# Overlapping the V projection, modulation matmuls and first attention score steps with the layer-0 QK pipeline, with re-planned PSUM rings and scratch

A Trainium2 kernel in raw Bass for eight cores, reviewed for correctness before it was run.

## The reference

~~~python
import math
import jax, jax.numpy as jnp
from jax import lax
import numpy as np
D_MODEL = 1024
BATCH = 16
SEQ = 256
DEPTH = 2
DEC_BATCH = 8
DEC_SEQ = 1024
PAST_LEN = 512
GRID_W = 64
N_MIXERS = 2
N_ATTN_LAYERS = (DEPTH + 1) // 2
N_RET_LAYERS = DEPTH // 2
N_HEADS = 8
N_KV_HEADS = 2
HEAD_DIM = D_MODEL // N_HEADS
GROUP = N_HEADS // N_KV_HEADS
ROPE_BASE = 10000.0
Q_BLOCK = 128
RET_HEADS = 4
RET_DK = D_MODEL // RET_HEADS
RET_DV = D_MODEL // RET_HEADS
RET_CHUNK = 128
D_FF = 4 * D_MODEL
EPS = 1e-6
kernel_name = 'hybrid_flow_gqa_retention_prefix_step'
def rms_norm(x, g):
    x32 = x.astype(jnp.float32)
    y = x32 * lax.rsqrt(jnp.mean(x32 * x32, axis=-1, keepdims=True) + EPS)
    return (y * g.astype(jnp.float32)).astype(x.dtype)
def adaln_params(cond, w, b):
    m = (jax.nn.silu(cond) @ w + b)[:, None, :]
    return jnp.split(m, 6, axis=-1)
def modulate(h, shift, scale):
    return h * (1.0 + scale) + shift
def axial_rope(x):
    n, d = x.shape[1], x.shape[-1]
    quarter = d // 4
    n_rows = n // GRID_W
    rows = jnp.broadcast_to(jnp.arange(n_rows)[:, None], (n_rows, GRID_W)).reshape(-1)
    cols = jnp.broadcast_to(jnp.arange(GRID_W)[None, :], (n_rows, GRID_W)).reshape(-1)
    freqs = ROPE_BASE ** (-jnp.arange(quarter, dtype=jnp.float32) / quarter)
    ang = jnp.stack([rows.astype(jnp.float32)[:, None] * freqs,
                     cols.astype(jnp.float32)[:, None] * freqs], axis=1)
    cos = jnp.cos(ang)[None, :, None]
    sin = jnp.sin(ang)[None, :, None]
    xs = x.astype(jnp.float32).reshape(x.shape[:-1] + (2, 2, quarter))
    x1 = xs[..., 0, :]
    x2 = xs[..., 1, :]
    out = jnp.stack([x1 * cos - x2 * sin, x2 * cos + x1 * sin], axis=-2)
    return out.reshape(x.shape).astype(x.dtype)
def attn_qkv(h, w_qkv, q_norm, k_norm, use_rope):
    b, n, _ = h.shape
    qkv = h @ w_qkv
    nq = N_HEADS * HEAD_DIM
    nk = N_KV_HEADS * HEAD_DIM
    q = qkv[..., :nq].reshape(b, n, N_HEADS, HEAD_DIM)
    k = qkv[..., nq:nq + nk].reshape(b, n, N_KV_HEADS, HEAD_DIM)
    v = qkv[..., nq + nk:].reshape(b, n, N_KV_HEADS, HEAD_DIM)
    q = rms_norm(q, q_norm)
    k = rms_norm(k, k_norm)
    if use_rope:
        q = axial_rope(q)
        k = axial_rope(k)
    return q, k, v
def block_attention(q, k, v):
    b, nq = q.shape[:2]
    nb = nq // Q_BLOCK
    qb = q.reshape(b, nb, Q_BLOCK, N_KV_HEADS, GROUP, HEAD_DIM).transpose(1, 0, 2, 3, 4, 5)
    scale = HEAD_DIM ** -0.5
    k32 = k.astype(jnp.float32)
    v32 = v.astype(jnp.float32)
    def one_block(qi):
        s = jnp.einsum('bqkgd,bskd->bkgqs', qi.astype(jnp.float32), k32) * scale
        p = jax.nn.softmax(s, axis=-1)
        return jnp.einsum('bkgqs,bskd->bqkgd', p, v32).astype(q.dtype)
    o = lax.map(one_block, qb)
    return o.transpose(1, 0, 2, 3, 4, 5).reshape(b, nq, N_HEADS * HEAD_DIM)
def retention_chunkwise(q, k, v, log_gamma, s0, strict):
    b, h, n, dk = q.shape
    dv = v.shape[-1]
    nc = n // RET_CHUNK
    idx = jnp.arange(RET_CHUNK, dtype=jnp.float32)
    diff = idx[:, None] - idx[None, :]
    mask = (diff > 0) if strict else (diff >= 0)
    lg = log_gamma.astype(jnp.float32)
    decay_mask = jnp.where(mask[None], jnp.exp(lg[:, None, None] * jnp.where(mask, diff, 0.0)[None]), 0.0)
    q_decay = jnp.exp(lg[:, None] * (idx + 1.0)[None])
    k_decay = jnp.exp(lg[:, None] * (RET_CHUNK - 1.0 - idx)[None])
    chunk_decay = jnp.exp(lg * RET_CHUNK)
    def to_chunks(x):
        return x.astype(jnp.float32).reshape(b, h, nc, RET_CHUNK, x.shape[-1]).transpose(2, 0, 1, 3, 4)
    def step(s, inp):
        qc, kc, vc = inp
        scores = jnp.einsum('bhid,bhjd->bhij', qc, kc) * decay_mask[None]
        intra = jnp.einsum('bhij,bhjv->bhiv', scores, vc)
        inter = jnp.einsum('bhid,bhdv->bhiv', qc, s) * q_decay[None, :, :, None]
        s_new = s * chunk_decay[None, :, None, None] + jnp.einsum(
            'bhjd,bhjv->bhdv', kc * k_decay[None, :, :, None], vc)
        return s_new, intra + inter
    s_fin, o = lax.scan(step, s0.astype(jnp.float32), (to_chunks(q), to_chunks(k), to_chunks(v)))
    o = o.transpose(1, 2, 0, 3, 4).reshape(b, h, n, dv)
    return o, s_fin
def retention_mixer(h, w_qkvg, decay_logit, gn_w, w_o, s0_fwd, s0_bwd, use_rope):
    b, n, _ = h.shape
    proj = h @ w_qkvg
    dk_tot = RET_HEADS * RET_DK
    dv_tot = RET_HEADS * RET_DV
    q = proj[..., :dk_tot].reshape(b, n, RET_HEADS, RET_DK)
    k = proj[..., dk_tot:2 * dk_tot].reshape(b, n, RET_HEADS, RET_DK)
    v = proj[..., 2 * dk_tot:2 * dk_tot + dv_tot].reshape(b, n, RET_HEADS, RET_DV)
    g = proj[..., 2 * dk_tot + dv_tot:]
    if use_rope:
        q = axial_rope(q)
        k = axial_rope(k)
    q = q * (RET_DK ** -0.5)
    q = q.transpose(0, 2, 1, 3)
    k = k.transpose(0, 2, 1, 3)
    v = v.transpose(0, 2, 1, 3)
    log_gamma = jax.nn.log_sigmoid(decay_logit.astype(jnp.float32))
    o_f, s_f = retention_chunkwise(q, k, v, log_gamma[0], s0_fwd, False)
    o_b, s_b = retention_chunkwise(jnp.flip(q, 2), jnp.flip(k, 2), jnp.flip(v, 2),
                                   log_gamma[1], s0_bwd, True)
    o = o_f + jnp.flip(o_b, 2)
    mu = jnp.mean(o, axis=-1, keepdims=True)
    var = jnp.mean(jnp.square(o - mu), axis=-1, keepdims=True)
    o = (o - mu) * lax.rsqrt(var + EPS)
    o = o.transpose(0, 2, 1, 3).reshape(b, n, dv_tot) * gn_w.astype(jnp.float32)
    out = (jax.nn.silu(g) * o.astype(h.dtype)) @ w_o
    return out, s_f, s_b
def sq_relu_mlp(h, w1, w2):
    return jnp.square(jax.nn.relu(h @ w1)) @ w2
def setup_inputs(seed: int = 0) -> dict:
    key = jax.random.key(seed)
    ks = jax.random.split(key, 24)
    f32 = jnp.float32
    D = D_MODEL
    qkv_w = (N_HEADS + 2 * N_KV_HEADS) * HEAD_DIM
    ret_w = 2 * RET_HEADS * RET_DK + 2 * RET_HEADS * RET_DV
    gamma = 1.0 - 2.0 ** (-5.0 - jnp.arange(RET_HEADS, dtype=f32))
    base_logit = jnp.log(gamma) - jnp.log1p(-gamma)
    return {
        'x_prompt': jax.random.normal(ks[0], (BATCH, SEQ, D), f32),
        'x_sample': jax.random.normal(ks[1], (DEC_BATCH, DEC_SEQ, D), f32),
        'cache_k': jax.random.normal(ks[2], (DEC_BATCH, N_ATTN_LAYERS, PAST_LEN, N_KV_HEADS, HEAD_DIM), f32),
        'cache_v': jax.random.normal(ks[3], (DEC_BATCH, N_ATTN_LAYERS, PAST_LEN, N_KV_HEADS, HEAD_DIM), f32),
        'state_ret': 2.0 * jax.random.normal(ks[4], (DEC_BATCH, N_RET_LAYERS, 2, RET_HEADS, RET_DK, RET_DV), f32),
        'c': jax.random.normal(ks[5], (DEC_BATCH, D), f32),
        'c_ctx': jax.random.normal(ks[6], (D,), f32),
        'w_mod': 0.5 * D ** -0.5 * jax.random.normal(ks[7], (DEPTH, D, 6 * D), f32),
        'b_mod': 0.02 * jax.random.normal(ks[8], (DEPTH, 6 * D), f32),
        'norm_g': 1.0 + 0.02 * jax.random.normal(ks[9], (DEPTH, 2, D), f32),
        'attn_w_qkv': D ** -0.5 * jax.random.normal(ks[10], (N_ATTN_LAYERS, D, qkv_w), f32),
        'attn_q_norm': 1.0 + 0.02 * jax.random.normal(ks[11], (N_ATTN_LAYERS, HEAD_DIM), f32),
        'attn_k_norm': 1.0 + 0.02 * jax.random.normal(ks[12], (N_ATTN_LAYERS, HEAD_DIM), f32),
        'attn_w_o': D ** -0.5 * jax.random.normal(ks[13], (N_ATTN_LAYERS, N_HEADS * HEAD_DIM, D), f32),
        'ret_w_qkvg': D ** -0.5 * jax.random.normal(ks[14], (N_RET_LAYERS, D, ret_w), f32),
        'ret_decay_logit': base_logit[None, None, :] + 0.1 * jax.random.normal(ks[15], (N_RET_LAYERS, 2, RET_HEADS), f32),
        'ret_gn_w': 1.0 + 0.02 * jax.random.normal(ks[16], (N_RET_LAYERS, RET_HEADS * RET_DV), f32),
        'ret_w_o': (RET_HEADS * RET_DV) ** -0.5 * jax.random.normal(ks[17], (N_RET_LAYERS, RET_HEADS * RET_DV, D), f32),
        'mlp_w1': D ** -0.5 * jax.random.normal(ks[18], (DEPTH, D, D_FF), f32),
        'mlp_w2': D_FF ** -0.5 * jax.random.normal(ks[19], (DEPTH, D_FF, D), f32),
        'final_norm_g': 1.0 + 0.02 * jax.random.normal(ks[20], (D,), f32),
    }
def reference(x_prompt, x_sample, cache_k, cache_v, state_ret, c, c_ctx,
              w_mod, b_mod, norm_g, attn_w_qkv, attn_q_norm, attn_k_norm, attn_w_o,
              ret_w_qkvg, ret_decay_logit, ret_gn_w, ret_w_o, mlp_w1, mlp_w2, final_norm_g):
    xp = x_prompt
    xs = x_sample
    new_k, new_v, new_s = [], [], []
    for i in range(DEPTH):
        mc = adaln_params(c_ctx[None, :], w_mod[i], b_mod[i])
        ms = adaln_params(c, w_mod[i], b_mod[i])
        hp = modulate(rms_norm(xp, norm_g[i, 0]), mc[0], mc[1])
        hs = modulate(rms_norm(xs, norm_g[i, 0]), ms[0], ms[1])
        j = i // N_MIXERS
        if i % N_MIXERS == 0:
            qp, kp, vp = attn_qkv(hp, attn_w_qkv[j], attn_q_norm[j], attn_k_norm[j], False)
            op = block_attention(qp, kp, vp) @ attn_w_o[j]
            new_k.append(kp)
            new_v.append(vp)
            qs, ks_, vs = attn_qkv(hs, attn_w_qkv[j], attn_q_norm[j], attn_k_norm[j], True)
            k_all = jnp.concatenate([cache_k[:, j].astype(ks_.dtype), ks_], axis=1)
            v_all = jnp.concatenate([cache_v[:, j].astype(vs.dtype), vs], axis=1)
            os_ = block_attention(qs, k_all, v_all) @ attn_w_o[j]
        else:
            zero = jnp.zeros((xp.shape[0], RET_HEADS, RET_DK, RET_DV), jnp.float32)
            op, sf, sb = retention_mixer(hp, ret_w_qkvg[j], ret_decay_logit[j], ret_gn_w[j], ret_w_o[j],
                                         zero, zero, False)
            new_s.append(jnp.stack([sf, sb], axis=1))
            os_, _, _ = retention_mixer(hs, ret_w_qkvg[j], ret_decay_logit[j], ret_gn_w[j], ret_w_o[j],
                                        state_ret[:, j, 0], state_ret[:, j, 1], True)
        xp = xp + mc[2] * op
        xs = xs + ms[2] * os_
        hp = modulate(rms_norm(xp, norm_g[i, 1]), mc[3], mc[4])
        hs = modulate(rms_norm(xs, norm_g[i, 1]), ms[3], ms[4])
        xp = xp + mc[5] * sq_relu_mlp(hp, mlp_w1[i], mlp_w2[i])
        xs = xs + ms[5] * sq_relu_mlp(hs, mlp_w1[i], mlp_w2[i])
    y_prompt = rms_norm(xp, final_norm_g)
    y_sample = rms_norm(xs, final_norm_g)
    new_cache_k = jnp.stack(new_k, axis=1)
    new_cache_v = jnp.stack(new_v, axis=1)
    new_state_ret = jnp.stack(new_s, axis=1)
    return (y_prompt, y_sample, new_cache_k, new_cache_v, new_state_ret)
~~~

## The kernel before

This version passed the check below.

Parts that the change does not touch are left out, as marked.

~~~python
import numpy as np
import concourse.bass as bass
import concourse.mybir as mybir
from concourse.bass_utils import run_bass_kernel_spmd
F32 = mybir.dt.float32
BF16 = mybir.dt.bfloat16
I32 = mybir.dt.int32
AF = mybir.ActivationFunctionType
ALU = mybir.AluOpType
NCORES = 8
D = 1024
NT = 1536
EPS = 1e-6
NSLOT = 4
SAME_ENGINE_SYNC = True
class Buf:
    __slots__ = ("name", "w", "r", "sem", "nd", "excl")
    def __init__(self, name, sem=None):
        self.name = name
        self.excl = False
        self.w = None
        self.r = []
        self.sem = sem
        self.nd = 0
class Eng:
    def __init__(self, name, eng, sem, is_pe=False):
        self.name = name
        self.eng = eng
# ... lines 29 to 33 left out
class Sched:
# ... lines 35 to 40 left out
    def add_engine(self, name, eng, is_pe=False):
        sem = self.nc.alloc_semaphore(name=f"sem_{name}")
# ... lines 43 to 46 left out
    def dma_buf(self, name):
        sem = self.nc.alloc_semaphore(name=f"dsem_{name}")
        self.sems["d:" + name] = sem
        return Buf(name, sem="d:" + name)
    def _wait(self, e, deps):
# ... lines 52 to 57 left out
        for k, v in best.items():
            if e.seen.get(k, 0) < v:
                e.eng.wait_ge(self.sems[k], v)
                e.seen[k] = v
    @staticmethod
    def _deps(reads, writes):
        deps = []
        for b in reads:
# ... lines 66 to 73 left out
        return deps
    def op(self, ename, fn, reads=(), writes=(), inc=True):
        e = self.engs[ename]
        self._wait(e, self._deps(reads, writes))
        ins = fn()
        tok = (e.name, e.count + 1)
# ... lines 80 to 91 left out
        return ins
    def dma(self, qname, out, in_, reads=(), writes=(), chan=None, arena=True):
        e = self.engs[qname]
        self._wait(e, self._deps(reads, writes))
        cb = chan if chan is not None else (list(writes) + list(reads))[0]
        assert cb.sem is not None, cb.name
# ... lines 98 to 142 left out
def run_pipeline(items, offsets):
# ... lines 144 to 153 left out
    return out
def pipeline_steps(items, offsets):
    out = []
    n = len(items)
# ... lines 158 to 167 left out
def build(nsteps=None, dbg=False):
    nc = bass.Bass("TRN2", target_bir_lowering=False)
    S = Sched(nc)
# ... lines 171 to 175 left out
    def din(name, shape):
        return nc.dram_tensor(name, shape, F32, kind="ExternalInput").ap()
    def dout(name, shape):
        return nc.dram_tensor(name, shape, F32, kind="ExternalOutput").ap()
# ... lines 180 to 193 left out
    xT = nc.alloc_sbuf_tensor("xT", [128, 3, 8, 512], F32)
    hT = nc.alloc_sbuf_tensor("hT", [128, 8, NT], BF16)
    wsl = nc.alloc_sbuf_tensor("wsl", [128, NSLOT, 4096], BF16)
    sqr = nc.alloc_sbuf_tensor("sqr", [128, 4, 512], BF16)
    rsr = nc.alloc_sbuf_tensor("rsr", [128, 4, 512], F32)
    tmr = nc.alloc_sbuf_tensor("tmr", [128, 3, 512], F32)
    identf = nc.alloc_sbuf_tensor("identf", [128, 128], F32)
    identb = nc.alloc_sbuf_tensor("identb", [128, 128], BF16)
    onesb = nc.alloc_sbuf_tensor("onesb", [128, 128], BF16)
    PTb = nc.alloc_sbuf_tensor("PTb", [128, 128], BF16)
    modT = nc.alloc_sbuf_tensor("modT", [128, 2, 48, 2], F32)
    cst = nc.alloc_sbuf_tensor("cst_sb", [128, 170], F32)
# ... lines 206 to 212 left out
    gsT = nc.alloc_sbuf_tensor("gsT", [128, 2, 2, 8, 2], F32)
    scT = nc.alloc_sbuf_tensor("scT", [128, 8, 2], BF16)
    Lt = nc.alloc_sbuf_tensor("Lt", [128, 8], F32)
    nLt = nc.alloc_sbuf_tensor("nLt", [128, 8], F32)
    dk = nc.alloc_sbuf_tensor("dk", [128, 2, 2, 4], F32)
    bB = nc.alloc_sbuf_tensor("bB", [128, 4], F32)
    mhalf = nc.alloc_sbuf_tensor("mhalf", [128, 2], F32)
    ln16 = nc.alloc_sbuf_tensor("ln16", [128, 1], F32)
    cdt = nc.alloc_sbuf_tensor("cdt", [128, 8], F32)
    maskt = nc.alloc_sbuf_tensor("maskt", [128, 4, 384], F32)
    smallt = nc.alloc_sbuf_tensor("smallt", [128, 4, 24], F32)
    ARENA_BYTES = 74 * 1024
    arena = nc.alloc_sbuf_tensor("arena", [128, ARENA_BYTES // 2], BF16)
    ps = nc.alloc_psum_tensor("ps", [128, 8, 512], F32)
# ... lines 227 to 241 left out
    AR = Arena()
# ... lines 243 to 260 left out
    slot_bufs = [S.dma_buf(f"slot{i}") for i in range(NSLOT)]
    def mm(out, lhsT, rhs, start, stop, r, w, inc=True):
        return S.op("pe", lambda: nc.tensor.matmul(out, lhsT, rhs, start=start, stop=stop), r, w, inc)
    def tr(out, in_, ident, r, w, inc=True):
        return S.op("pe", lambda: nc.tensor.transpose(out, in_, ident), r, w, inc)
    def act(out, in_, func, r, w, bias=None, scale=None):
# ... lines 267 to 271 left out
        return S.op("act", lambda: nc.scalar.activation(out=out, in_=in_, func=func, **kw), r, w)
    def tt(out, in0, in1, op, r, w, eng="dve"):
        e = nc.vector if eng == "dve" else nc.gpsimd
        return S.op(eng, lambda: e.tensor_tensor(out=out, in0=in0, in1=in1, op=op), r, w)
    def ts(out, in0, s1, s2, op0, op1, r, w, eng="dve"):
        e = nc.vector if eng == "dve" else nc.gpsimd
        if op1 is None:
            return S.op(eng, lambda: e.tensor_scalar(out=out, in0=in0, scalar1=s1, scalar2=None, op0=op0), r, w)
        return S.op(eng, lambda: e.tensor_scalar(out=out, in0=in0, scalar1=s1, scalar2=s2, op0=op0, op1=op1), r, w)
    def stt(out, in0, scalar, in1, op0, op1, r, w):
        return S.op("dve", lambda: nc.vector.scalar_tensor_tensor(out=out, in0=in0, scalar=scalar, in1=in1, op0=op0, op1=op1), r, w)
    def cp(eng, out, in_, r, w):
        if eng == "act":
            return act(out, in_, AF.Copy, r, w)
        e = nc.vector if eng == "dve" else nc.gpsimd
        return S.op(eng, lambda: e.tensor_copy(out, in_), r, w)
    ev_flip = [0]
    def evac(out, in_, r, w):
        ev_flip[0] ^= 1
        return cp("act" if ev_flip[0] else "dve", out, in_, r, w)
# ... lines 292 to 301 left out
    def prefetch():
        while stream_pos[0] < min(len(stream), hold[0]) and len(free_slots) > reserve[0]:
# ... lines 304 to 309 left out
            stream_pos[0] += 1
    def ensure(blk):
        prefetch()
        assert blk.slot is not None, blk.idx
    def release(blk):
        free_slots.append(blk.slot)
        prefetch()
    def v8(flat):
        return flat.rearrange("p (k n) -> p k n", k=8)
    def wblk(src):
# ... lines 320 to 339 left out
    def setup_ret_pieces():
# ... lines 341 to 344 left out
        def pA():
# ... lines 346 to 348 left out
            act(Lt[:], Lt[:], AF.Ln, [b_L], [b_L])
            ts(nLt[:], Lt[:], -1.0, None, ALU.mult, None, [b_L], [b_L])
            ts(bB[:], Lt[:, 4:8], -257.0, -2.772588722239781, ALU.mult, ALU.add, [b_L], [b_L])
            for par in range(2):
                act(dk[:, 0, par, :], Lt[:, 0:4], AF.Exp, [b_L, b_rc], [b_ret], scale=nef[:, par:par + 1])
                act(dk[:, 1, par, :], Lt[:, 4:8], AF.Exp, [b_L, b_rc], [b_ret], scale=neb[:, par:par + 1])
            act(cdt[:], Lt[:], AF.Exp, [b_L], [b_ret], scale=-256.0)
        def pM(h):
            def g():
                e = f(4352 + h * 1536, 384)
                ts(e, dneg, Lt[:, 4 + h:5 + h], None, ALU.mult, None, [b_L, b_rc], [b_e[h]])
                stt(e, dpos, Lt[:, h:h + 1], e, ALU.mult, ALU.add, [b_L, b_rc, b_e[h]], [b_e[h]])
                act(maskt[:, h, :], e, AF.Exp, [b_e[h], b_id], [b_ret] + b_early, bias=ln16[:, 0:1], scale=-1.0)
            return g
        return [pA, pM(0), pM(1), pM(2), pM(3)]
    def x_dma(t):
        def f():
            S.dma("sp", xT[:, t], d_xT[:, t], writes=[b_xT[kc][t] for kc in range(8)], chan=b_xd[t],
                  arena=False)
        return f
    tiny_q = []
    def drain():
        while tiny_q:
            tiny_q.pop(0)()
    def mod_blk(l, hb, bank=None, spread=False):
        blk = wblk(d_wmod[l, hb])
        def emit():
            ensure(blk)
            sv = v8(wsl[:, blk.slot, :])
            bk = 7 if spread else (bank_ring.next() if bank is None else bank)
            ops = []
            for oc in range(4):
                for kc in range(8):
                    ops.append(lambda oc=oc, kc=kc: mm(ps[:, bk, oc * 2:oc * 2 + 2], sv[:, kc, oc * 128:(oc + 1) * 128], scT[:, kc, :],
                                                       kc == 0, kc == 7, [blk.buf, b_const], [b_ps[bk]], inc=(kc == 7)))
            def fin():
                w = hb // 2
                c0 = hb * 4
                pv = ps[:, bk, 0:8].rearrange("p (c n) -> p c n", n=2)
                for n in range(2):
                    tt(modT[:, l, c0:c0 + 4, n], pv[:, :, n], bmodt[:, l, c0:c0 + 4], ALU.add, [b_ps[bk], b_const], [b_mod[l][w]])
                release(blk)
                if hb in (3, 9):
                    wn = 0 if hb == 3 else 1
                    wsc = 1 if hb == 3 else 4
                    for n in range(2):
                        stt(gsT[:, l, wn, :, n], modT[:, l, wsc * 8:wsc * 8 + 8, n], 1.0, ngt[:, l, wn, :], ALU.add, ALU.mult,
                            [b_mod[l][wsc], b_const], [b_gs[l][wn]])
            if spread:
                tiny_q.extend(ops)
                tiny_q.append(fin)
            else:
                for o_ in ops:
# ... lines 402 to 407 left out
    def tm_any():
        u = tm_ring.next()
        return tmr[:, u, :], b_tm[u]
    def tile_norm(l, wn, t, sqv=None, c0=0, w=512):
        n = 1 if t < 2 else 0
        wsh = 0 if wn == 0 else 3
        sl = slice(t * 512 + c0, t * 512 + c0 + w)
        cs = slice(c0, c0 + w)
        ru = t + 1
        sqs = {}
        def sq(kc):
            def f():
                sqs[kc] = (hT[:, kc, sl], b_hT[kc][t]) if sqv is None else sqv()
                act(sqs[kc][0], xT[:, t, kc, cs], AF.Square, [b_xT[kc][t]], [sqs[kc][1]])
            return f
        def ones():
            bk = bank_ring.next()
            for kc in range(8):
                mm(ps[:, bk, 0:w], onesb[:], sqs[kc][0], kc == 0, kc == 7, [sqs[kc][1], b_id], [b_ps[bk]], inc=(kc == 7))
            act(rsr[:, ru, cs], ps[:, bk, 0:w], AF.Ln, [b_ps[bk], b_id], [b_rs[ru]], bias=epsb[:, 0:1], scale=1.0 / D)
            act(rsr[:, ru, cs], rsr[:, ru, cs], AF.Exp, [b_rs[ru]], [b_rs[ru]], scale=-0.5)
        def xm(kcs):
            def f():
                for kc in kcs:
                    u = tm_ring.next()
                    tt(tmr[:, u, :], xT[:, t, kc, cs], rsr[:, ru, cs], ALU.mult, [b_xT[kc][t], b_rs[ru]], [b_tm[u]], eng=("pool" if kc % 2 else "dve"))
                    g_ = gsT[:, l, wn, kc, n:n + 1]; sh = modT[:, l, wsh * 8 + kc, n:n + 1]
                    if kc % 2:
                        act(hT[:, kc, sl], tmr[:, u, :], AF.Identity, [b_tm[u], b_gs[l][wn], b_mod[l][wsh]], [b_hT[kc][t]], bias=sh, scale=g_)
                    else:
                        ts(hT[:, kc, sl], tmr[:, u, :], g_, sh, ALU.mult, ALU.add, [b_tm[u], b_gs[l][wn], b_mod[l][wsh]], [b_hT[kc][t]])
            return f
        def xf(kcs):
            def f():
                for kc in kcs:
                    x_ = xT[:, t, kc, cs]; xb = b_xT[kc][t]
                    stt(x_, x_, fngt[:, kc:kc + 1], rsr[:, ru, cs], ALU.mult, ALU.mult, [xb, b_rs[ru], b_const], [xb])
                k0 = kcs[0]
                S.dma("sp", o_yT[:, t, k0:k0 + 2, cs], xT[:, t, k0:k0 + 2, cs], reads=[b_xT[k][t] for k in kcs], chan=b_xd[t])
            return f
        body = xm if l is not None else xf
        return sq, [ones] + [body((2 * i, 2 * i + 1)) for i in range(4)]
    def tile_proj(lhs, rhs, resid, norms, parts=((0, 0, 512), (1, 0, 512), (2, 0, 512))):
        out = []
        prev = []
        for (t, c0, w), nm in zip(parts, norms):
            for oc in range(8):
                def grp(oc=oc, t=t, c0=c0, w=w, nm=nm):
                    bk = bank_ring.next()
                    for c in range(8):
                        la, lb = lhs(c, oc); ra, rb = rhs(c, t)
# ... lines 459 to 461 left out
                out.append(grp)
                if prev and oc >= 1:
                    out.append(prev.pop(0))
            prev = list(nm[1])
        return out, prev
    def mix(groups, extra, start):
        out = []
        ex = list(extra)
        for i, g in enumerate(groups):
            out.append(g)
            if i >= start and ex:
                out.append(ex.pop(0))
        return out + ex
    def proj_ws(blk, nchunk, kcn, slot_view, rhs_fn, rhs_bufs_fn, evac_fn, tiles=(0, 1, 2), after_tile=None):
        ensure(blk)
        sv = slot_view(wsl[:, blk.slot, :])
        def grp(oc, t):
            bk = bank_ring.next()
            for kc in range(kcn):
                mm(ps[:, bk, :], sv[:, kc, oc * 128:(oc + 1) * 128], rhs_fn(kc, t), kc == 0, kc == kcn - 1,
                   [blk.buf] + rhs_bufs_fn(kc, t), [b_ps[bk]], inc=(kc == kcn - 1))
                if tiny_q and kc < kcn - 1:
                    tiny_q.pop(0)()
            evac_fn(oc, t, bk)
        if after_tile is None:
# ... lines 487 to 489 left out
        else:
            pending = None
            for t in tiles:
                for oc in range(nchunk):
                    grp(oc, t)
                    if pending is not None and oc == 1:
                        after_tile(pending)
                        pending = None
                pending = t
            after_tile(pending)
        release(blk)
    def tsl(t):
        return slice(t * 512, (t + 1) * 512)
    A = {}
    def attn_alloc():
        AR.reset()
        A["qT"] = AR.bf(8 * NT).rearrange("p (h n) -> p h n", h=8)
        A["kT"] = AR.bf(2 * 2048).rearrange("p (h n) -> p h n", h=2)
        A["V"] = AR.bf(16 * 260).rearrange("p (c h n) -> p c h n", c=16, h=2)
        oP = AR.off // 2
        A["P"] = AR.bf(8 * 512)
        A["cos"] = AR.f32(1024); A["sin"] = AR.f32(1024)
        A["scr"] = AR.f32(2048)
        A["P24"] = arena[:, oP:oP + 12288]
        assert AR.off // 2 == oP + 12288
        A["qn"] = AR.bf(4 * 512).rearrange("p (r n) -> p r n", r=4)
        A["rq3"] = AR.f32(512); A["t1c"] = AR.f32(512)
        A["b_qT"] = [[Buf(f"qT{h}_{t}") for t in range(3)] for h in range(8)]
        A["b_kT"] = [[Buf(f"kT{h}_{r}") for r in range(4)] for h in range(2)]
        A["b_V"] = [Buf(f"V{r}") for r in range(4)]
        A["b_V1"] = Buf("Vone")
        A["b_P"] = [Buf(f"P{u}") for u in range(8)]
        A["b_tab"] = S.dma_buf("atab"); A["b_tabc"] = S.dma_buf("atabc")
        A["b_qn"] = [Buf(f"qn{i}") for i in range(4)]
        A["b_scr"] = [S.dma_buf(f"scr{i}") for i in range(4)]
        A["b_ntm"] = [Buf(f"ntm{i}") for i in range(2)]
        A["b_ckb"] = S.dma_buf("ckb")
        A["b_cvb"] = S.dma_buf("cvb")
        A["P_ring"] = Ring(range(12)); A["qn_ring"] = Ring(range(4)); A["t1_ring"] = Ring([(tmr[:, 0, :], b_tm[0]), (tmr[:, 1, :], b_tm[1]), (A["t1c"], Buf("t1c"))])
        A["main_ring"] = Ring([0, 1, 2, 3]); A["aux_ring"] = Ring([4, 5, 6, 7])
        A["ntm_ring"] = Ring([(A["scr"][:, i * 512:(i + 1) * 512], A["b_ntm"][i]) for i in range(2)]
                             + [(maskt[:].rearrange("p a n -> p (a n)")[:, i * 512:(i + 1) * 512], b_early[i]) for i in range(3)])
        A["t2_ring"] = Ring([(tmr[:, 2, :], [b_tm[2]]), (A["P"][:, 4 * 512:6 * 512].bitcast(F32), [A["b_P"][4], A["b_P"][5]])])
        rq2 = A["P"][:, 6 * 512:8 * 512].bitcast(F32)
        A["rq_ring"] = Ring([(rsr[:, 0, :], [b_rs[0]]), (rq2, [A["b_P"][6], A["b_P"][7]]), (A["rq3"], [Buf("rq3")])])
    def attn_vone():
        S.op("pool", lambda: nc.gpsimd.memset(A["V"][:, :, :, 128:130], 1.0), [], [A["b_V1"]])
    def attn_tab():
        S.dma("sp", A["cos"], d_cosA[:, :], writes=[A["b_tabc"]])
        S.dma("sp", A["sin"], d_sinA[:, :], writes=[A["b_tab"]])
    def attn_cache():
        S.dma("pool", A["kT"][:, :, 0:512], d_ckT[:, :, :], writes=[A["b_kT"][0][0], A["b_kT"][1][0]], chan=A["b_ckb"])
        for hh in range(2):
            S.dma("pool", A["V"][:, 0:4, hh, 0:128], d_cv[:, hh * 128:(hh + 1) * 128].rearrange("(c p) n -> p c n", p=128), writes=[A["b_V"][0]],
                  chan=A["b_cvb"])
    def qk_items(blk, heads, is_k):
        items = []
        gcol = 1 if is_k else 0
        for (oc, hd) in heads:
            for t in range(3):
                st = {}
                sl = tsl(t)
                def s0(oc=oc, t=t, st=st, sl=sl):
                    ensure(blk)
                    sv = v8(wsl[:, blk.slot, :])
                    bk = A["main_ring"].next()
                    st["bk"] = bk
                    for kc in range(8):
                        mm(ps[:, bk, :], sv[:, kc, oc * 128:(oc + 1) * 128], hT[:, kc, sl], kc == 0, kc == 7,
                           [blk.buf, b_hT[kc][t]], [b_ps[bk]], inc=(kc == 7))
                    u = sq_ring.next()
                    st["sq"] = u
                    act(sqr[:, u, :], ps[:, bk, :], AF.Square, [b_ps[bk]], [b_sq[u]])
                def s1(st=st):
                    u = st["sq"]
                    b2 = A["aux_ring"].next()
                    mm(ps[:, b2, :], onesb[:], sqr[:, u, :], True, True, [b_sq[u], b_id], [b_ps[b2]])
                    rq, rqb = A["rq_ring"].next()
                    st["rq"] = (rq, rqb)
                    act(rq, ps[:, b2, :], AF.Ln, [b_ps[b2], b_id], rqb, bias=epsb[:, 0:1], scale=1.0 / 128)
                    act(rq, rq, AF.Exp, rqb, rqb, scale=-0.5)
                def s2(hd=hd, t=t, st=st, sl=sl):
                    bk = st["bk"]
                    rq, rqb = st["rq"]
                    if t < 2:
                        qi = A["qn_ring"].next()
                        st["qn"] = qi
                        stt(A["qn"][:, qi, :], ps[:, bk, :], qknt[:, gcol:gcol + 1], rq, ALU.mult, ALU.mult,
                            [b_ps[bk], b_const] + rqb, [A["b_qn"][qi]])
                    elif not is_k:
                        stt(A["qT"][:, hd, sl], ps[:, bk, :], qknt[:, gcol:gcol + 1], rq, ALU.mult, ALU.mult,
                            [b_ps[bk], b_const] + rqb, [A["b_qT"][hd][2]])
                    else:
                        bP = A["b_P"]
                        kn32 = A["P"][:, hd * 1024:(hd + 1) * 1024].bitcast(F32)
                        ub = [bP[2 * hd], bP[2 * hd + 1]]
                        stt(kn32, ps[:, bk, :], qknt[:, 1:2], rq, ALU.mult, ALU.mult, [b_ps[bk], b_const] + rqb, ub)
                        cp("act", A["kT"][:, hd, 1536:2048], kn32, ub, [A["b_kT"][hd][3]])
                        S.dma("sp", o_nkT[hd], kn32, reads=ub, chan=A["b_scr"][hd])
                def s3(t=t, st=st, sl=sl):
                    if t >= 2:
                        return
                    qi = st["qn"]
                    b3 = A["aux_ring"].next()
                    st["b3"] = b3
                    mm(ps[:, b3, :], PTb[:], A["qn"][:, qi, :], True, True, [A["b_qn"][qi], b_PT], [b_ps[b3]])
                    t1, t1b = A["t1_ring"].next()
                    st["t1"] = (t1, t1b)
                    tt(t1, A["qn"][:, qi, :], A["cos"][:, sl], ALU.mult, [A["b_qn"][qi], A["b_tabc"]], [t1b], eng="pool")
                def s4(hd=hd, t=t, st=st, sl=sl):
                    if t >= 2:
                        return
                    b3 = st["b3"]; t1, t1b = st["t1"]
                    t2, t2b = A["t2_ring"].next()
                    tt(t2, ps[:, b3, :], A["sin"][:, sl], ALU.mult, [b_ps[b3], A["b_tab"]], t2b)
                    if is_k:
                        dst = A["kT"][:, hd, 512 + t * 512:512 + (t + 1) * 512]; db = A["b_kT"][hd][1 + t]
                    else:
                        dst = A["qT"][:, hd, sl]; db = A["b_qT"][hd][t]
                    tt(dst, t1, t2, ALU.add, [t1b] + t2b, [db], eng=("pool" if hd % 2 else "dve"))
                items.append([s0, s1, s2, s3, s4, t])
        return items
    def v_proj(blk):
        ensure(blk)
        sv = v8(wsl[:, blk.slot, :])
        nvst = A["scr"][:, 1024:2048].rearrange("p (j c) -> p j c", j=4)
        for tc in range(12):
            t = tc // 4
            bk = bank_ring.next()
            for kc in range(8):
                mm(ps[:, bk, 0:256], hT[:, kc, tc * 128:(tc + 1) * 128], sv[:, kc, 256:512], kc == 0, kc == 7,
                   [blk.buf, b_hT[kc][t]], [b_ps[bk]], inc=(kc == 7))
            if tc < 8:
                evac(A["V"][:, 4 + tc, :, 0:128], ps[:, bk, 0:256].rearrange("p (h n) -> p h n", h=2), [b_ps[bk]], [A["b_V"][1 + t]])
            else:
                cp("dve", nvst[:, tc - 8, :], ps[:, bk, 0:256], [b_ps[bk]], [A["b_scr"][2], A["b_scr"][3]])
                cp("act", A["V"][:, 4 + tc, :, 0:128], nvst[:, tc - 8, :].rearrange("p (h n) -> p h n", h=2), [A["b_scr"][2], A["b_scr"][3]], [A["b_V"][3]])
        if True:
            S.dma("sp", o_nv.rearrange("(j p) c -> p j c", p=128), nvst, reads=[A["b_scr"][2], A["b_scr"][3]], chan=A["b_scr"][2])
    def attention_steps():
        long_ = [dict(h=h, t=t, q0=t * 512, qn=512, kcs=list(range(12))) for t in range(2) for h in range(8)]
        short = [dict(h=h, t=2, q0=1024 + pbi * 256, qn=512, kcs=[12 + 2 * pbi, 13 + 2 * pbi], pair=True) for pbi in range(2) for h in range(0, 8, 2)]
        items = []
        for i, it in enumerate(long_):
            items.append(it)
            if i >= 1 and i % 2 and short:
                items.append(short.pop(0))
            if i == 12 and short:
                items.append(short.pop(0))
        assert not short
        s_ring = Ring([0, 2])
        acc_ring = Ring([4, 5, 6])
        micro = []
        for it in items:
            it["st"] = {}
            for j in range(0, len(it["kcs"]), 2):
                micro.append((it, j, it["kcs"][j:j + 2]))
        def kbuf(kvh, kc):
            if kc < 4:
                return A["b_kT"][kvh][0]
# ... lines 650 to 652 left out
        def vbuf(kc):
            if kc < 4:
                return A["b_V"][0]
            if kc < 12:
                return A["b_V"][1 + (kc - 4) // 4]
            return A["b_V"][3]
        def qview(it):
            h = it["h"]; q0 = it["q0"]
# ... lines 661 to 665 left out
        def att_begin():
            toks = lambda bs: [tk for b in bs for tk in b.r + ([b.w] if b.w else [])]
            A["b_P24"] = list(A["b_P"])
            for i in range(16):
                b = Buf(f"P24_{i}")
                b.r = toks([A["b_tabc"], A["b_tab"]] if i < 8 else A["b_scr"] + A["b_ntm"])
                A["b_P24"].append(b)
        def S_step(it, j, kcs):
            def f():
                h = it["h"]; kvh = h // 4
                bk = s_ring.next()
                qv, qb = qview(it)
                for i, kc in enumerate(kcs):
                    mm(pv2(ps[:, bk + i, :], it), A["kT"][:, kvh, kc * 128:(kc + 1) * 128], qv, True, True, [kbuf(kvh, kc)] + qb, [b_ps[bk + i]])
                    if tiny_q:
                        tiny_q.pop(0)()
                u = A["P_ring"].next()
                it["st"][j] = u
                act(A["P24"][:, u * 1024:(u + 1) * 1024].rearrange("p (b n) -> p b n", b=2), ps[:, bk:bk + 2, :], AF.Exp, [b_ps[bk], b_ps[bk + 1]],
                    [A["b_P24"][2 * u], A["b_P24"][2 * u + 1]], scale=128.0 ** -0.5)
            return f
        def PV_part(it, lo, hi):
            def f():
                kvh = it["h"] // 4
                nk_ = len(it["kcs"])
                for x in range(lo, hi):
                    qc, i = divmod(x, nk_)
                    if qc % 2 == 0 and i == 0:
                        it["acc", qc // 2] = acc_ring.next()
                    ob = it["acc", qc // 2]
# ... lines 696 to 699 left out
                    mm(ps[:, ob, o0:o0 + 129], A["P24"][:, p0:p0 + 128], A["V"][:, kc, kvh, 0:129], i == 0, i == nk_ - 1,
                       [vbuf(kc), A["b_V1"], A["b_P24"][2 * u + i % 2]], [b_ps[ob]], inc=(i == nk_ - 1 or x == hi - 1))
                    if tiny_q and x % 4 == 3:
                        tiny_q.pop(0)()
                    if i == nk_ - 1 and qc % 2 == 1:
                        a = qc // 2
                        if a == 0:
# ... lines 707 to 710 left out
                        rc = smallt[:, su, 0:2]
                        S.op("dve", lambda ov=ov, rc=rc: nc.vector.reciprocal(rc, ov[:, :, 128]), [b_ps[ob]], [b_small[su]])
                        tt(A["qn"][:, oi, a * 256:(a + 1) * 256].rearrange("p (c n) -> p c n", c=2), ov[:, :, 0:128],
                           rc.unsqueeze(2).broadcast_to([128, 2, 128]), ALU.mult, [b_ps[ob], b_small[su]], [A["b_on"][oi][a]])
# ... lines 715 to 748 left out
        LAG = 6
# ... lines 750 to 767 left out
    M = {}
# ... lines 769 to 847 left out
    R = {}
# ... lines 849 to 887 left out
    def ret_alloc():
# ... lines 889 to 892 left out
        for x in R["b_qf"] + R["b_qb"]:
            x.r = list(b.r); x.w = b.w
    def ret_rcs():
        S.dma("sp", R["rcs"], d_rcs[:, :], writes=[R["b_rcs"]] + [b for _, b in sqx], chan=R["b_rcs"])
        S.dma("sp", R["rowi"], d_rconst[:, 768:1024], writes=[R["b_rowi"]])
# ... lines 898 to 901 left out
    def ret_head(h):
# ... lines 903 to 991 left out
        def kT(t):
# ... lines 993 to 1018 left out
            return f
        def upd_mm(d, slot, vsrc, vb):
            bk = R["core"].next()
            for kk in range(2):
# ... lines 1023 to 1026 left out
        def upd(i):
# ... lines 1028 to 1036 left out
            return f
        def updP(s_, d):
            def f():
                bk = upd_mm(d, s_, R["vP"][:, 2 * s_:2 * s_ + 2, :], R["b_v"][2])
# ... lines 1041 to 1135 left out
    def ret_out_steps(norms):
        blkO = [wblk(d_wro[i]) for i in range(2)]
        def sv(c):
            return wsl[:, blkO[c // 4].slot, :].rearrange("p (k n) -> p k n", k=4)[:, c % 4, :]
        def prep(i):
# ... lines 1141 to 1159 left out
    epsb = nc.alloc_sbuf_tensor("epsb", [128, 1], F32)
# ... lines 1161 to 1163 left out
    def snap(name):
        return lambda: snaps.__setitem__(name, S.snapshot())
    def wsnap(name, pe=True):
        def f():
            for e in S.engs.values():
# ... lines 1169 to 1171 left out
    def n0_sq(t, kcs, engs):
        def f():
            for kc in kcs:
# ... lines 1175 to 1177 left out
                else:
                    tt(h_, x_, x_, ALU.mult, [b_xT[kc][t]], [b_hT[kc][t]], eng=engs[kc % len(engs)])
        return f
    n0_ru = {}
    def n0_stat(t):
        def f():
            bk = A["aux_ring"].next()
            for kc in range(8):
                mm(ps[:, bk, :], onesb[:], hT[:, kc, tsl(t)], kc == 0, kc == 7, [b_hT[kc][t], b_id], [b_ps[bk]], inc=(kc == 7))
            ru = nrs_ring.next()
            n0_ru[t] = ru
            act(rsr[:, ru, :], ps[:, bk, :], AF.Ln, [b_ps[bk], b_id], [b_rs[ru]], bias=epsb[:, 0:1], scale=1.0 / D)
            act(rsr[:, ru, :], rsr[:, ru, :], AF.Exp, [b_rs[ru]], [b_rs[ru]], scale=-0.5)
        return f
    n0_tm = {}
    def n0_xr(t, kcs, engs):
        def f():
            for kc in kcs:
# ... lines 1196 to 1201 left out
                n0_tm[t, kc] = (q_, bb)
                ru = n0_ru[t]
                tt(q_, xT[:, t, kc, :], rsr[:, ru, :], ALU.mult, [b_xT[kc][t], b_rs[ru]], bb, eng=engs[kc % len(engs)])
        return f
    def n0_md(t, kcs, on_act=False):
        n = 1 if t < 2 else 0
        def f():
            for kc in kcs:
# ... lines 1210 to 1213 left out
                else:
                    ts(hT[:, kc, tsl(t)], q_, g_, sh, ALU.mult, ALU.add, bb + [b_gs[0][0], b_mod[0][0]], [b_hT[kc][t]])
        return f
    def attn_hold_off():
        hold[0] = 10 ** 6
        attn_cache()
        prefetch()
    MODB = {hb: mod_blk(0, hb) for hb in (0, 2, 1, 3)}
    bq0 = wblk(d_wqkv[0]); bq1 = wblk(d_wqkv[1]); bkv = wblk(d_wqkv[2])
    def dma_front():
        hold[0] = 7
# ... lines 1225 to 1228 left out
    def dma_mid():
        S.wait_tokens("sp", [slot_bufs[3].w])
        attn_tab()
    def dma_x2():
        S.wait_tokens("sp", [bq0.buf.w])
        x_dma(1)()
        S.wait_tokens("sp", [bq1.buf.w])
        x_dma(2)()
    steps.append(dma_front)
    steps.append(setup)
    steps.append(attn_alloc)
    steps.append(attn_vone)
    steps.append(dma_mid)
    steps.append(setup_silu)
    steps.append(n0_sq(0, range(8), ("act", "dve", "pool", "dve")))
    steps.append(n0_stat(0))
    steps.append(n0_xr(0, range(8), ("dve", "dve", "pool")))
    for hb in (0, 2, 1, 3):
        steps.append(MODB[hb])
    steps.append(dma_x2)
    steps.append(n0_md(0, range(8)))
    marks['attn_alloc'] = len(steps)
    qitems = qk_items(bq0, [(i, i) for i in range(4)], False) + qk_items(bq1, [(i, 4 + i) for i in range(4)], False) \
        + qk_items(bkv, [(0, 0), (1, 1)], True)
    qitems = sorted(qitems, key=lambda it: it[5])
    NX = {}
    for t, b_ in ((1, 4), (2, 13)):
        for i in range(4):
            NX[b_ + i] = [n0_sq(t, (2 * i, 2 * i + 1), ("act",))]
        NX[b_ + 4] = [n0_stat(t)]
        NX[b_ + 5] = [n0_xr(t, (0, 1, 2), ("dve",)), n0_md(t, (0, 1, 2), True), n0_xr(t, (3, 4, 5), ("dve",)), n0_md(t, (3, 4, 5), True),
                      n0_xr(t, (6, 7), ("dve",)), n0_md(t, (6, 7), True)]
    NX[19] = [attn_hold_off]
    for s_, cur in enumerate(pipeline_steps([it[:5] for it in qitems], [0, 1, 2, 3, 4])):
        steps.extend(cur)
        if s_ in NX:
            steps.extend(NX[s_])
    steps.append(lambda: v_proj(bkv))
    steps.append(lambda: (release(bq0), release(bq1), release(bkv)))
    marks['qkv_done'] = len(steps)
    att, att_last = attention_steps()
    ex0 = [mod_blk(0, hb, spread=True) for hb in range(4, 10)]
    stride = max(1, len(att) // 8)
    for i, f in enumerate(att):
        steps.append(f)
        if ex0 and i % stride == stride - 1:
            steps.append(ex0.pop(0))
    steps.extend(ex0)
    steps.append(drain)
    marks['attn_done'] = len(steps)
    steps.append(snap("s1"))
    def sqx_init():
        sqx.extend([(A["P24"][:, i * 512:(i + 1) * 512], A["b_P24"][i]) for i in range(16)])
        A["sqx_ring"] = Ring(sqx)
    steps.append(sqx_init)
    n01 = [tile_norm(0, 1, t, lambda: A["sqx_ring"].next()) for t in range(3)]
    bwo = [wblk(d_wo[half]) for half in range(2)]
    def wo_lhs(c, oc):
        b_ = bwo[oc // 4]
        if b_.slot is None:
            ensure(b_)
        return v8(wsl[:, b_.slot, :])[:, c, (oc % 4) * 128:(oc % 4 + 1) * 128], b_.buf
    out, tail01 = tile_proj(wo_lhs, lambda c, t: (hT[:, c, tsl(t)], b_hT[c][t]), resid_evac(0, 2, 0), n01)
    steps.append(lambda: bank_ring.__setattr__("i", 0))
    steps.extend(out[:2])
    steps.append(att_last)
    steps.extend(out[2:])
    steps.append(lambda: (release(bwo[0]), release(bwo[1])))
    marks['l0_mixer_done'] = len(steps)
    steps.append(wsnap("s1", False))
    steps.append(mlp_alloc)
    rp = setup_ret_pieces()
    ret_layout()
    extras0 = [[(0, 10)], [(0, 11)]] + [[(1, 2 * i), (1, 2 * i + 1), rp[i]] for i in range(5)] + [[lambda: ret_rcs()]]
    out, tail10 = mlp_steps(0, extras0, tail01, [tile_norm(1, 0, t) for t in range(3)])
    steps.extend(out)
    marks['l0_done'] = len(steps)
    steps.append(snap("s2"))
    steps.append(wsnap("s2", False))
    steps.append(steal_slot)
    steps.append(ret_alloc)
    items = [(1.5 + 0.5 * i, 2, f) for i, f in enumerate(tail10)]
    for h in range(4):
        items.extend(ret_head(h))
    out, tail11 = ret_out_steps([tile_norm(1, 1, t) for t in range(3)])
    items.extend(out)
    items.sort(key=lambda x: (x[0], x[1]))
    steps.extend([x[2] for x in items])
    marks['l1_mixer_done'] = len(steps)
    fparts = ((0, 0, 512), (1, 0, 512), (2, 0, 256), (2, 256, 256))
    steps.append(snap("s3"))
    steps.append(wsnap("s3", False))
    steps.append(mlp_alloc)
    out, tailF = mlp_steps(1, [(1, 10), (1, 11)], tail11, [tile_norm(None, None, t, None, c0, w) for t, c0, w in fparts], fparts)
    steps.extend(out)
    marks['l1_done'] = len(steps)
    steps.extend(tailF)
    if dbg:
        print('marks', marks)
    print('nsteps', len(steps)) if dbg else None
    for f in steps:
        f()
    S.full_barrier()
    return nc
_CACHE = {}
def _rope_tables():
# ... lines 1335 to 1344 left out
    P = np.zeros((128, 128), np.float32)
# ... lines 1346 to 1350 left out
    PT = np.ascontiguousarray(P.T)
# ... lines 1352 to 1365 left out
_DK = np.concatenate([np.arange(0, 64), np.arange(128, 192), np.arange(64, 128), np.arange(192, 256)])
_IDK = np.argsort(_DK)
# ... lines 1368 to 1421 left out
~~~

## The change

The change fills idle TensorE time in the layer-0 QKV phase. The V projection is split into twelve groups, and four modulation blocks are spread as single matmuls. All of this is woven into the software pipeline that does QK normalisation and RoPE.

Bank 7 is set aside for the modulation matmuls, so the auxiliary ring shrinks to three banks, and the RoPE combine is placed before the next rotation matmul. Near the end the rings move to banks 4-7, so that the first attention score steps can start in banks 0-3. V staging moves to `maskt`, the probability ring starts in the dead table region, and the later modulation blocks and the norm's engine split are rebalanced to match.

~~~diff
--- before.py
+++ after.py
@@ -429,11 +429,11 @@
         def xm(kcs):
             def f():
                 for kc in kcs:
                     u = tm_ring.next()
-                    tt(tmr[:, u, :], xT[:, t, kc, cs], rsr[:, ru, cs], ALU.mult, [b_xT[kc][t], b_rs[ru]], [b_tm[u]], eng=("pool" if kc % 2 else "dve"))
+                    tt(tmr[:, u, :], xT[:, t, kc, cs], rsr[:, ru, cs], ALU.mult, [b_xT[kc][t], b_rs[ru]], [b_tm[u]])
                     g_ = gsT[:, l, wn, kc, n:n + 1]; sh = modT[:, l, wsh * 8 + kc, n:n + 1]
-                    if kc % 2:
+                    if kc != 3:
                         act(hT[:, kc, sl], tmr[:, u, :], AF.Identity, [b_tm[u], b_gs[l][wn], b_mod[l][wsh]], [b_hT[kc][t]], bias=sh, scale=g_)
                     else:
                         ts(hT[:, kc, sl], tmr[:, u, :], g_, sh, ALU.mult, ALU.add, [b_tm[u], b_gs[l][wn], b_mod[l][wsh]], [b_hT[kc][t]])
             return f
@@ -524,10 +524,10 @@
         A["b_scr"] = [S.dma_buf(f"scr{i}") for i in range(4)]
         A["b_ntm"] = [Buf(f"ntm{i}") for i in range(2)]
         A["b_ckb"] = S.dma_buf("ckb")
         A["b_cvb"] = S.dma_buf("cvb")
-        A["P_ring"] = Ring(range(12)); A["qn_ring"] = Ring(range(4)); A["t1_ring"] = Ring([(tmr[:, 0, :], b_tm[0]), (tmr[:, 1, :], b_tm[1]), (A["t1c"], Buf("t1c"))])
-        A["main_ring"] = Ring([0, 1, 2, 3]); A["aux_ring"] = Ring([4, 5, 6, 7])
+        A["P_ring"] = Ring(list(range(4, 12)) + list(range(4))); A["qn_ring"] = Ring(range(4)); A["t1_ring"] = Ring([(tmr[:, 0, :], b_tm[0]), (tmr[:, 1, :], b_tm[1]), (A["t1c"], Buf("t1c"))])
+        A["main_ring"] = Ring([0, 1, 2, 3]); A["aux_ring"] = Ring([4, 5, 6])
         A["ntm_ring"] = Ring([(A["scr"][:, i * 512:(i + 1) * 512], A["b_ntm"][i]) for i in range(2)]
                              + [(maskt[:].rearrange("p a n -> p (a n)")[:, i * 512:(i + 1) * 512], b_early[i]) for i in range(3)])
         A["t2_ring"] = Ring([(tmr[:, 2, :], [b_tm[2]]), (A["P"][:, 4 * 512:6 * 512].bitcast(F32), [A["b_P"][4], A["b_P"][5]])])
         rq2 = A["P"][:, 6 * 512:8 * 512].bitcast(F32)
@@ -556,8 +556,10 @@
                     st["bk"] = bk
                     for kc in range(8):
                         mm(ps[:, bk, :], sv[:, kc, oc * 128:(oc + 1) * 128], hT[:, kc, sl], kc == 0, kc == 7,
                            [blk.buf, b_hT[kc][t]], [b_ps[bk]], inc=(kc == 7))
+                        if tiny_q and kc < 7:
+                            tiny_q.pop(0)()
                     u = sq_ring.next()
                     st["sq"] = u
                     act(sqr[:, u, :], ps[:, bk, :], AF.Square, [b_ps[bk]], [b_sq[u]])
                 def s1(st=st):
@@ -608,25 +610,28 @@
                         dst = A["qT"][:, hd, sl]; db = A["b_qT"][hd][t]
                     tt(dst, t1, t2, ALU.add, [t1b] + t2b, [db], eng=("pool" if hd % 2 else "dve"))
                 items.append([s0, s1, s2, s3, s4, t])
         return items
-    def v_proj(blk):
-        ensure(blk)
-        sv = v8(wsl[:, blk.slot, :])
-        nvst = A["scr"][:, 1024:2048].rearrange("p (j c) -> p j c", j=4)
-        for tc in range(12):
+    def v_group(blk, tc):
+        def f():
+            ensure(blk)
+            sv = v8(wsl[:, blk.slot, :])
+            nvst = maskt[:].rearrange("p a n -> p (a n)")[:, 0:1024].rearrange("p (j c) -> p j c", j=4)
             t = tc // 4
-            bk = bank_ring.next()
+            bk = A["aux_ring"].next()
             for kc in range(8):
                 mm(ps[:, bk, 0:256], hT[:, kc, tc * 128:(tc + 1) * 128], sv[:, kc, 256:512], kc == 0, kc == 7,
                    [blk.buf, b_hT[kc][t]], [b_ps[bk]], inc=(kc == 7))
+                if tiny_q and kc < 7:
+                    tiny_q.pop(0)()
             if tc < 8:
-                evac(A["V"][:, 4 + tc, :, 0:128], ps[:, bk, 0:256].rearrange("p (h n) -> p h n", h=2), [b_ps[bk]], [A["b_V"][1 + t]])
-            else:
-                cp("dve", nvst[:, tc - 8, :], ps[:, bk, 0:256], [b_ps[bk]], [A["b_scr"][2], A["b_scr"][3]])
-                cp("act", A["V"][:, 4 + tc, :, 0:128], nvst[:, tc - 8, :].rearrange("p (h n) -> p h n", h=2), [A["b_scr"][2], A["b_scr"][3]], [A["b_V"][3]])
-        if True:
-            S.dma("sp", o_nv.rearrange("(j p) c -> p j c", p=128), nvst, reads=[A["b_scr"][2], A["b_scr"][3]], chan=A["b_scr"][2])
+                cp("dve", A["V"][:, 4 + tc, :, 0:128], ps[:, bk, 0:256].rearrange("p (h n) -> p h n", h=2), [b_ps[bk]], [A["b_V"][1 + t]])
+                return
+            cp("dve", nvst[:, tc - 8, :], ps[:, bk, 0:256], [b_ps[bk]], [b_early[0], b_early[1]])
+            cp("act", A["V"][:, 4 + tc, :, 0:128], nvst[:, tc - 8, :].rearrange("p (h n) -> p h n", h=2), [b_early[0], b_early[1]], [A["b_V"][3]])
+            if tc == 11:
+                S.dma("sp", o_nv.rearrange("(j p) c -> p j c", p=128), nvst, reads=[b_early[0], b_early[1]], chan=A["b_scr"][2])
+        return f
     def attention_steps():
         long_ = [dict(h=h, t=t, q0=t * 512, qn=512, kcs=list(range(12))) for t in range(2) for h in range(8)]
         short = [dict(h=h, t=2, q0=1024 + pbi * 256, qn=512, kcs=[12 + 2 * pbi, 13 + 2 * pbi], pair=True) for pbi in range(2) for h in range(0, 8, 2)]
         items = []
@@ -1257,18 +1262,33 @@
             NX[b_ + i] = [n0_sq(t, (2 * i, 2 * i + 1), ("act",))]
         NX[b_ + 4] = [n0_stat(t)]
         NX[b_ + 5] = [n0_xr(t, (0, 1, 2), ("dve",)), n0_md(t, (0, 1, 2), True), n0_xr(t, (3, 4, 5), ("dve",)), n0_md(t, (3, 4, 5), True),
                       n0_xr(t, (6, 7), ("dve",)), n0_md(t, (6, 7), True)]
-    NX[19] = [attn_hold_off]
-    for s_, cur in enumerate(pipeline_steps([it[:5] for it in qitems], [0, 1, 2, 3, 4])):
+    def rebank():
+        A["main_ring"].items = [4, 5, 6]
+        A["aux_ring"].items = [7]
+        drain()
+    att, att_last = attention_steps()
+    exq = [mod_blk(0, hb, spread=True) for hb in range(4, 4 + 4)]
+    NX.setdefault(6, []).append(attn_hold_off)
+    for i, s_ in enumerate((9, 10, 11, 12, 15, 16, 19, 20, 20, 21, 22, 23)):
+        NX.setdefault(s_, []).append(v_group(bkv, i))
+    for i, e_ in enumerate(exq):
+        NX.setdefault((7, 11, 15, 19)[i], []).extend([drain, e_])
+    NX.setdefault(23, []).append(rebank)
+    NX.setdefault(24, []).append(lambda: release(bq0))
+    NX.setdefault(25, []).extend(att[0:2])
+    NX.setdefault(28, []).append(lambda: release(bq1))
+    NX.setdefault(30, []).append(lambda: release(bkv))
+    for i in range(6):
+        NX.setdefault(26 + i, []).append(att[2 + i])
+    for s_, cur in enumerate(pipeline_steps([(it[0], it[1], it[2], it[4], it[3]) for it in qitems], [0, 1, 2, 4, 3])):
         steps.extend(cur)
         if s_ in NX:
             steps.extend(NX[s_])
-    steps.append(lambda: v_proj(bkv))
-    steps.append(lambda: (release(bq0), release(bq1), release(bkv)))
     marks['qkv_done'] = len(steps)
-    att, att_last = attention_steps()
-    ex0 = [mod_blk(0, hb, spread=True) for hb in range(4, 10)]
+    att = att[8:]
+    ex0 = [mod_blk(0, hb, spread=True) for hb in range(8, 12)] + [mod_blk(1, hb, spread=True) for hb in range(2)]
     stride = max(1, len(att) // 8)
     for i, f in enumerate(att):
         steps.append(f)
         if ex0 and i % stride == stride - 1:
@@ -1298,9 +1318,15 @@
     steps.append(wsnap("s1", False))
     steps.append(mlp_alloc)
     rp = setup_ret_pieces()
     ret_layout()
-    extras0 = [[(0, 10)], [(0, 11)]] + [[(1, 2 * i), (1, 2 * i + 1), rp[i]] for i in range(5)] + [[lambda: ret_rcs()]]
+    rest = [(1, hb) for hb in range(2, 10)]
+    extras0 = [[rest.pop(0)], [rest.pop(0)]]
+    for i in range(5):
+        k_ = len(rest) // (5 - i)
+        extras0.append(rest[:k_] + [rp[i]])
+        del rest[:k_]
+    extras0.append([lambda: ret_rcs()])
     out, tail10 = mlp_steps(0, extras0, tail01, [tile_norm(1, 0, t) for t in range(3)])
     steps.extend(out)
     marks['l0_done'] = len(steps)
     steps.append(snap("s2"))
~~~

## The check

The check is the build for the chip, then a run in the instruction-level simulator with its race detector on. The run must end, and the outputs must be finite and agree with the reference within bounds. The ways it can end:

A. it passes
B. a data race: two accesses to the same memory (SBUF, PSUM or DRAM) that nothing orders, a PSUM bank conflict among them
C. a semaphore race: a wait that different increments can meet, or an increment or clear that is not ordered with a wait and can change what the wait sees
D. deadlock or hang: instructions wait on each other for ever, whether the build finds the cycle, the simulator stops, or the run times out
E. NaN or inf turns up in an output or on the way
F. wrong values: finite, but they differ from the reference by more than the check allows
G. a read of memory that was never written or still holds another tile's data, or an access out of bounds
H. the build refuses the kernel: no space, an operand or instruction that the hardware rules do not allow, or a check of the builder such as low-precision accumulation
I. the chip stops the program with an error

## The review, before the run

`Sched` orders accesses by emission order. An early overwrite is therefore not a race: a late reader simply waits for the newer writer. The question for each ring is whether a slot comes round again before its last reader has been emitted.

**Checked and found safe**
- Main ring: `s0(i)` fills a bank and `s2(i)` reads it two steps later. Four banks suffice, and so do `[4, 5, 6]` after `rebank`.
- First score step: it comes in NX[26] and writes banks 0-1. `s2(23)`, the last reader of banks 0-3, is emitted earlier, in step 25.
- Bank 7: `drain` runs in `rebank` right after `aux_ring.items = [7]`, before the auxiliary ring hands out bank 7. `s4(19)` runs in step 23, so after that only `s1` uses the auxiliary ring.
- Weight slots: three hold `bq0`, `bq1` and `bkv`, and one cycles through `exq`, with `drain` before each `ensure`. The releases at 24, 28 and 30 follow the last `s0` on each block.
- `tiny_q` inside a matmul group: `fin` waits only on PE increments already emitted, so there is no cycle.
- `nvst` in `maskt[0:1024]` is exactly `b_early[0]` and `b_early[1]`. The output DMA is recorded as a reader of both.
- `att_begin` in step 25 follows the last readers of `cos`, `sin` and the norm scratch. `P_ring` starts at 4, so `kn32` in slots 0 and 1 is reached late and through the same `b_P` buffers.
- Modulation coverage: hb 4-7, then 8-11 with (1,0) and (1,1), then (1,2) to (1,9) split 1, 1, 1, 1, 1, 1, 2. Each precedes its use.
- The `xm` change moves work between engines only.

**Least trusted: `A["aux_ring"] = Ring([4, 5, 6])` in step 20**

`s3(j)` takes a bank in step j+3 and writes the rotated q there. `s4(j)` reads it in step j+4: `tt(t2, ps[:, b3, :], A["sin"][:, sl], ...)`. The omitted `pipeline_steps` appears to emit the tuple in order, since that makes the s4/s3 swap useful: s0, s1, s2, s4, s3, then NX.

Between an `s3` and its `s4` the ring serves the NX allocations and the next `s1`. One NX allocation gives b, b+1, b+2, and `s4` still finds b intact. Three banks leave no slack.

The V schedule is `(9, 10, 11, 12, 15, 16, 19, 20, 20, 21, 22, 23)`, with two groups in step 20. Items 10-19 are t=1, so `s3(17)` is live there (q head 7, t=1):
- step 20: `s3(17)` takes b
- NX[20]: `v_group(7)` takes b+1, `v_group(8)` takes b+2
- step 21: `s1(20)` takes b again, and its `mm(ps[:, b2, :], onesb[:], ...)` has start=True
- step 21: `s4(17)` reads b

No reader of b had been recorded, so PE does not wait. The Trainium skill's PSUM page says that such a first matmul overwrites. `s4(17)` then multiplies `sin` by item 20's sum of squares. Sorting the stages by offset, either way, or reversing the tuple also puts at least three allocations in this gap.

**Size of the error.** The sum of squares over 128 dimensions is about 150, where the rotated q is about 1. With sin² summing to roughly 25 over the head, the bad q has norm near 750. Scores against unit-variance keys then have a standard deviation near 750 · 128^-0.5 ≈ 66. The softmax is `AF.Exp` with only a scale and no maximum subtracted, so the largest of 1536 keys far exceeds 88 and exp overflows. Inf reaches both the row sum and P·V. The reciprocal of inf is 0, and 0 times inf gives NaN in head 7 for sample tokens 512-1023, hence in `y_sample`.

**Remaining doubts.** `Ring.next` is not shown. An index wrapped at increment time would fail at `items = [7]`, because 58 earlier calls leave index 1. The extra DVE read of b beside ACT's `Ln` relies on the `excl` handling of PSUM banks.

A 8%, B 4%, C 1%, D 2%, E 58%, F 20%, G 3%, H 4%, I 0%.

Forecast: E

## The result

The version produced NaN or inf.

~~~text
NonfiniteError: dt.float32@ps_set:[[4096, 128], [1, 1024]]_acted has 13262 nonfinite elements, 10.11810302734375%
~~~

## The repair

A later version passed the same check. Against the failing version:

~~~diff
--- before.py
+++ after.py
@@ -1264,19 +1264,19 @@
         NX[b_ + 5] = [n0_xr(t, (0, 1, 2), ("dve",)), n0_md(t, (0, 1, 2), True), n0_xr(t, (3, 4, 5), ("dve",)), n0_md(t, (3, 4, 5), True),
                       n0_xr(t, (6, 7), ("dve",)), n0_md(t, (6, 7), True)]
     def rebank():
         A["main_ring"].items = [4, 5, 6]
         A["aux_ring"].items = [7]
         drain()
     att, att_last = attention_steps()
     exq = [mod_blk(0, hb, spread=True) for hb in range(4, 4 + 4)]
     NX.setdefault(6, []).append(attn_hold_off)
-    for i, s_ in enumerate((9, 10, 11, 12, 15, 16, 19, 20, 20, 21, 22, 23)):
+    for i, s_ in enumerate((9, 10, 11, 12, 14, 15, 16, 18, 20, 21, 22, 23)):
         NX.setdefault(s_, []).append(v_group(bkv, i))
     for i, e_ in enumerate(exq):
         NX.setdefault((7, 11, 15, 19)[i], []).extend([drain, e_])
     NX.setdefault(23, []).append(rebank)
     NX.setdefault(24, []).append(lambda: release(bq0))
     NX.setdefault(25, []).extend(att[0:2])
     NX.setdefault(28, []).append(lambda: release(bq1))
     NX.setdefault(30, []).append(lambda: release(bkv))
     for i in range(6):
~~~

## Why

**The fault.** The new V schedule `(9, 10, 11, 12, 15, 16, 19, 20, 20, 21, 22, 23)` puts two groups in step 20, while the auxiliary ring has become `Ring([4, 5, 6])`. The stage `s3` takes a bank of that ring for the rotated q, and `s4` reads it one step later. Three banks allow only two further allocations in between.

The items are sorted by t, ten per t, so item 17 is q head 7 of t=1. With the stages emitted in tuple order:

1. Step 20: `s3(17)` takes bank b and writes the rotated q.
2. NX[20]: `v_group` for tc 7 takes the next bank, and tc 8 takes the one after.
3. Step 21: `s1(20)` is back at b. Its `mm(ps[:, b2, :], onesb[:], sqr[:, u, :], True, True, ...)` overwrites b with item 20's sums of squares.
4. Step 21: `s4(17)` executes `tt(t2, ps[:, b3, :], A["sin"][:, sl], ...)` on b and adds the product into `qT` of head 7.

Every access is ordered as emitted. `s1(20)` found no recorded reader of b, and `s4(17)` waits for the newer writer. The race detector therefore has nothing to report, and the values are still finite here.

**The message.** The named operand is 128 partitions of 1024 contiguous fp32 elements at a row pitch of 4096, which is two PSUM banks. That is the shape of `ps[:, bk:bk + 2, :]` in the `AF.Exp` of `S_step`. It has 131072 elements, and 13262 of them are 10.118 %.

fp32 exp overflows above about 88.7. For scores distributed normally, a 10.1 % upper tail puts that threshold at about 1.27 standard deviations, so the deviation is near 70. A sum of squares near 150 times the sine table gives about 66. The simulator stopped at this activation, before `y_sample` was written.

**Evidence for the order.** `pipeline_steps` is left out, but the runs narrow it down. With stages sorted by ascending offset, or with the tuple reversed, `s3(18)` would reuse b before `s4(17)` even with one V group in step 20, and the repaired version passes. With descending offsets, tc 8 itself would overwrite 256 columns of b with V values of order one, which does not explain overflow at this rate. Tuple order fits both runs.

**The repair.** It changes one line, to `(9, 10, 11, 12, 14, 15, 16, 18, 20, 21, 22, 23)`. What counts is that tc 7 leaves step 20. Then `s3(17)` holds b, tc 8 and `s1(20)` take the other two banks, and `s4(17)` reads its own data.

No step now has two extra allocations: the `n0_stat` calls sit in steps 8 and 17, where no V group runs. This is a cure and does not merely hide the message. The ring still has no spare bank.

Moving tc 4, 5 and 6 to 14, 15 and 16 removes no collision, since each was alone in its step before. Moving tc 6 to 18 and tc 7 to 19 alone should do (not run), as should a fourth auxiliary bank, though bank 7 now serves the modulation matmuls (not run).

The rest of the change stands in the passing version: the `xm` engine split, the staging in `maskt`, `P_ring`, `rebank` and the modulation redistribution.

**Not settled.** The message names neither head nor tile. That the failing activation belongs to head 7, t=1 is counted from the code and supported by the fraction.

## On a chip

It would do harm on a chip too: the code's own semaphores enforce this emission order, and the skill's PSUM page says a matmul opening a group overwrites the data, so head 7's rotated q for sample tokens 512-1023 would be replaced there as well. The exp has no maximum subtracted, so wrong probabilities are to be expected; whether they come out as inf on the chip, the pages do not settle. This rests on the code and that page; no chip run is shown.

## The review in hindsight

The review named the fault and the letter. The deciding step was to count allocations between one `s3` and its `s4`, "One NX allocation gives b, b+1, b+2, and `s4` still finds b intact", and then to look for a step with two, which the doubled 20 supplies.

It then sized the wrong value, reaching "a standard deviation near 750 · 128^-0.5 ≈ 66", and that turned a wrong-value fault into a forecast of overflow. The reported 10.118 % corresponds to about 70.

One sentence is looser than it looks. "Sorting the stages by offset, either way, or reversing the tuple also puts at least three allocations in this gap" is true as a count, but the descending order would leave V values of order one in the bank, which points to F and not E. The size argument holds only where `s1(20)` is the overwriter, and the review did not separate the two cases.

The review followed inf to NaN in `y_sample`; the tool stopped earlier, at the exp itself.

## What to carry to other kernels

When work is woven into a software pipeline that takes PSUM banks from a ring, count for each bank every allocation between the write and its last read, including those of the inserted work, and compare the count with the ring's length at the busiest step. A scheduler that orders accesses as emitted turns a ring that is too short into ordered wrong data, so a race detector stays silent. A duplicated number in a schedule list, next to a ring that has just been shortened, deserves a trace by hand. Estimate the size of the stray value as well: in front of an exp without a maximum subtracted, it decides between wrong values and inf.
